# A change to a kernel

A Trainium2 kernel in raw Bass for eight cores. Each change is traced through the code before it is run; then its result is given, and at the end why.

## The inputs

From the reference program:

~~~python
D_MODEL = 1024
BATCH = 2
SEQ = 8192
DEPTH = 1
CHUNK = 64
N_LEFT_CHUNKS = 8
BAND = (N_LEFT_CHUNKS + 1) * CHUNK
MIX_WIDTH = D_MODEL
CONV_WIDTH = MIX_WIDTH // 2
ATTN_WIDTH = MIX_WIDTH - CONV_WIDTH
HEAD_DIM = 64
N_HEADS = ATTN_WIDTH // HEAD_DIM
CONV_KERNEL = 31
MAX_REL = 128
D_FF = 2816
FFN_CONV_KERNEL = 3
IN_COLS = 2 * CONV_WIDTH + 3 * ATTN_WIDTH
EPS = 1e-6
NEG_INF = -1e30
kernel_name = "chunk_causal_conformer_hybrid_block"
def setup_inputs(seed: int = 0) -> dict:
    key = jax.random.key(seed)
    ks = jax.random.split(key, 20)
    L = DEPTH
    nrm = jax.random.normal
    f32 = jnp.float32
    return {
        "x": nrm(ks[0], (BATCH, SEQ, D_MODEL), f32),
        "norm_mix_pre": 1.0 + 0.05 * nrm(ks[1], (L, D_MODEL), f32),
        "w_in": nrm(ks[2], (L, D_MODEL, IN_COLS), f32) * D_MODEL ** -0.5,
        "conv_dw_w": nrm(ks[3], (L, CONV_KERNEL, CONV_WIDTH), f32) * CONV_KERNEL ** -0.5,
        "conv_dw_b": 0.01 * nrm(ks[4], (L, CONV_WIDTH), f32),
        "conv_ln_g": 1.0 + 0.05 * nrm(ks[5], (L, CONV_WIDTH), f32),
        "conv_ln_b": 0.01 * nrm(ks[6], (L, CONV_WIDTH), f32),
        "rel_bias": 0.5 * nrm(ks[7], (L, N_HEADS, 2 * MAX_REL + 1), f32),
        "w_out": nrm(ks[8], (L, MIX_WIDTH, D_MODEL), f32) * MIX_WIDTH ** -0.5,
        "norm_mix_post": 1.0 + 0.05 * nrm(ks[9], (L, D_MODEL), f32),
        "norm_ffn_pre": 1.0 + 0.05 * nrm(ks[10], (L, D_MODEL), f32),
        "w_up": nrm(ks[11], (L, D_MODEL, 2 * D_FF), f32) * D_MODEL ** -0.5,
        "ffn_dw_w": nrm(ks[12], (L, FFN_CONV_KERNEL, 2 * D_FF), f32) * FFN_CONV_KERNEL ** -0.5,
        "ffn_dw_b": 0.01 * nrm(ks[13], (L, 2 * D_FF), f32),
        "w_down": nrm(ks[14], (L, D_FF, D_MODEL), f32) * D_FF ** -0.5,
        "norm_ffn_post": 1.0 + 0.05 * nrm(ks[15], (L, D_MODEL), f32),
    }
~~~

## The kernel

This version passes the check below. Parts that the changes do not touch are left out, as marked.

~~~python
import numpy as np
from contextlib import ExitStack
import concourse.bass as bass
import concourse.mybir as mybir
from concourse.bass_utils import run_bass_kernel_spmd
F32 = mybir.dt.float32
BF16 = mybir.dt.bfloat16
AF = mybir.ActivationFunctionType
ALU = mybir.AluOpType
D = 1024
NT = 21
NQ = 17
QC = NQ * 128
OWN = 2048
DFF = 2816
EPS = 1e-6
NB = 53200
GR = 128
FINE, FINE_END = 9216, 12288
NH = 260
NO = 257
class Sched:
    def __init__(self, nc, es):
        self.nc = nc
        self.es = es
        self.eng = {"pe": nc.tensor, "act": nc.scalar, "dve": nc.vector,
                    "pool": nc.gpsimd, "sp": nc.sync}
        self.sem = {e: es.enter_context(nc.semaphore("s_" + e)) for e in self.eng}
# ... lines 29 to 31 left out
        self.rd = {}
# ... lines 33 to 47 left out
        row = 16384 if name == "ps" else NB * 4
        off = (int(ap.offset) * esz) % row
        free = sorted([(s * esz, n) for s, n in dims[1:] if n > 1 and s != 0], reverse=True)
        runs = []
        def walk(o, d):
            span = sum(s * (n - 1) for s, n in d) + esz
            full = esz
            for s, n in d:
                full *= n
            if not d or full * 2 >= span or span <= 2 * GR:
                runs.append((o, o + span))
                return
            s, n = d[0]
            for i in range(n):
                walk(o + i * s, d[1:])
# ... lines 63 to 74 left out
    def _need(self, e, tok, out):
        if tok is None:
            return
        sem, name, val, peng = tok
        if peng == "pe" and e == "pe":
            return
        if self.known[e].get(name, 0) >= val:
            return
        cur = out.get(name)
        if cur is None or cur[2] < val:
            out[name] = tok
    def _emit_waits(self, e, need):
        kn = self.known[e]
        for name, tok in need.items():
            if kn.get(name, 0) >= tok[2]:
                continue
            self.eng[e].wait_ge(tok[0], tok[2])
            kn[name] = tok[2]
            for n, v in self.snap.get((name, tok[2]), {}).items():
                if kn.get(n, 0) < v:
                    kn[n] = v
# ... lines 96 to 110 left out
    def _record(self, tok, rc, wc):
        for c in rc:
            r = self.rd.get(c)
            if r is None:
                r = self.rd[c] = {}
            cur = r.get(tok[1])
            if cur is None or cur[2] < tok[2]:
                r[tok[1]] = tok
        for c in wc:
            self.wr[c] = tok
            self.rd[c] = {}
    def _cl(self, aps):
        out = []
        for a in aps:
            out += self.cells(a)
        return out
    def op(self, e, fn, reads=(), writes=()):
        rc, wc = self._cl(reads), self._cl(writes)
        self._deps(e, rc, wc)
        ins = fn(self.eng[e])
        self.cnt[e] += 1
        ins.then_inc(self.sem[e], 1)
        tok = (self.sem[e], "s_" + e, self.cnt[e], e)
        self.snap[(tok[1], tok[2])] = dict(self.known[e])
        self._record(tok, rc, wc)
        self.ninst[e] += 1
    def mm(self, fn, reads=(), writes=(), last=True):
        e = "pe"
        rc, wc = self._cl(reads), self._cl(writes)
        self._deps(e, rc, wc)
        ins = fn(self.eng[e])
        self.ninst[e] += 1
        tok = (self.sem[e], "s_pe", self.cnt[e] + 1, e)
        if last:
            self.cnt[e] += 1
            ins.then_inc(self.sem[e], 1)
            self.snap[(tok[1], tok[2])] = dict(self.known[e])
        self._record(tok, rc, wc)
    def dma(self, q, slot, fn, reads=(), writes=()):
        if slot not in self.dsem:
            self.dsem[slot] = [self.es.enter_context(self.nc.semaphore("d_" + slot)), 0]
        rc, wc = self._cl(reads), self._cl(writes)
        self._deps(q, rc, wc, self.dlast.get(slot))
        ins = fn(self.eng[q])
        ds = self.dsem[slot]
        ins.then_inc(ds[0], 16)
        ds[1] += 16
        tok = (ds[0], "d_" + slot, ds[1], None)
        self.dlast[slot] = tok
        self.snap[(tok[1], tok[2])] = dict(self.known[q])
        self._record(tok, rc, wc)
def cat(*lists):
    out = []
    for l in lists:
        out += list(l)
    return out
def build_program():
    nc = bass.Bass("TRN2", target_bir_lowering=False)
    dr = lambda name, shape, dt=F32, kind="ExternalInput": nc.dram_tensor(name, shape, dt, kind=kind).ap()
# ... lines 170 to 184 left out
    h1s = nc.dram_tensor("h1s", [OWN, D], F32).ap()
    scr1 = nc.dram_tensor("scr1", [4, 128, 8, NH], BF16).ap()
    scr2 = nc.dram_tensor("scr2", [4, 8, 128, 288], BF16).ap()
    with ExitStack() as es:
        S = Sched(nc, es)
        big = es.enter_context(nc.sbuf_tensor("big", [128, NB], F32))
        PS = es.enter_context(nc.psum_tensor("ps", [128, 8, 512], F32))
        def view(off, shape, dt):
            n = int(np.prod(shape))
            nb = n * (4 if dt == F32 else 2)
            assert off % 4 == 0 and nb % 4 == 0 and off + nb <= NB * 4, (off, nb)
            ap = big[:, off // 4:(off + nb) // 4]
            if dt != F32:
                ap = ap.bitcast(dt)
            if len(shape) == 2:
                ap = ap.rearrange("p (a b) -> p a b", a=shape[0])
            elif len(shape) == 3:
                ap = ap.rearrange("p (a b c) -> p a b c", a=shape[0], b=shape[1])
            return ap
        ident_f = view(0, [128], F32)
        ident_b = view(512, [128], BF16)
        smat = view(768, [128], BF16)
        gbA = view(1024, [1024], F32)
# ... lines 208 to 211 left out
        nh1 = view(10308, [1], F32)
        rden = view(10312, [8], F32)
        stat = view(10344, [448], F32)
        stat_i = [0]
        def newstat():
            i = stat_i[0]
            stat_i[0] += 1
            assert stat_i[0] <= 448
            return stat[:, i:i + 1]
        E = view(12288, [8, 1024], BF16)
        kT = view(28672, [4, 13 * 128], BF16)
        V1 = view(41984, [13, 8, 65], BF16)
        qT = [view(55552 + i * 4096, [4, 512], BF16) for i in range(2)]
        qh = view(63744, [4, 32], BF16)
        pT_ring = [view(64000 + i * 2048, [2, 512], BF16) for i in range(3)]
        attn_tok = view(70144, [4, 512], BF16)
        T = [view(64000 + i * 10240, [40, 16, 8], BF16) for i in range(2)]
        hin = view(84480, [4, 8, NH], BF16)
        cs = view(74240, [32, NO], BF16)
        attn_outT = view(90752, [4, QC], BF16)
        conv_outT = view(108160, [4, QC], BF16)
        hglu = view(108160, [4, 8, NH], BF16)
        cf = view(108160, [32, NO], F32)
        stage = view(125568, [4, 8, NO], BF16)
        mvr = [view(142080 + i * 1152, [NO], F32) for i in range(2)]
        cb_ring = [view(144384 + i * 1152, [2, NO], BF16) for i in range(3)]
        csq_ring = [view(147840 + i * 1152, [2, NO], BF16) for i in range(3)]
        etmp = [view(143360 + i * 2560, [640], F32) for i in range(3)]
        uT = {2: view(124800, [8, 512], BF16), 1: view(132992, [8, 128], BF16), 0: view(135040, [8, 512], BF16)}
        for i in range(3):
            uT[3 + i] = view(176256 + i * 8192, [8, 512], BF16)
        W_qkv = view(151680, [8, 1536], BF16)
        wsh = view(200832, [160, 8], BF16)
        mexp = view(203392, [16, 8], BF16)
        W_glu = view(12288, [8, 1024], BF16)
        xring = [view(28672 + i * 4096, [1024], F32) for i in range(4)]
# ... lines 248 to 258 left out
        NRING, PF = 8, 6
# ... lines 260 to 266 left out
        w_in_v = w_in_d.rearrange("(k p) c -> p k c", p=128)
        slot_of = lambda w: 12 if w == 0 else (w - 1) % 12
        psb = lambda b: PS[:, b, :]
        psb16 = lambda b: PS[:, b, :].bitcast(BF16)
        ring_i = [0]
        def nbank(n=6):
            i = ring_i[0] % n
            ring_i[0] += 1
            return i
        def rstd_from(ssq, out, n_feat):
            tmp = newstat()
            S.op("pool", lambda e: e.tensor_scalar(out=tmp, in0=ssq, scalar1=1.0 / n_feat, scalar2=EPS, op0=ALU.mult, op1=ALU.add),
                 [ssq], [tmp])
            S.op("pool", lambda e: e.tensor_tensor(out=out, in0=tmp, in1=nh1, op=ALU.pow), [tmp, nh1], [out])
# ... lines 281 to 284 left out
        def x_dma(w):
            i = pos[w] % 4
            S.dma("sp", "xt%d" % i, lambda e: e.dma_start(out=xring[i], in_=xw[w * 128:(w + 1) * 128, :]), [], [xring[i]])
        def s1a(w):
            i = pos[w] % 4
            xt, ub = xring[i], ubr[i]
            ssq, r = newstat(), newstat()
            S.op("act", lambda e: e.activation(out=junk1, in_=xt, func=AF.Square, accum_out=ssq), [xt], [junk1, ssq])
            rstd_from(ssq, r, D)
            S.op("dve", lambda e: e.scalar_tensor_tensor(out=ub, in0=xt, scalar=r, in1=gbA, op0=ALU.mult, op1=ALU.mult),
                 [xt, r, gbA], [ub])
        def s1b(w):
            ub = ubr[pos[w] % 4]
            pt = psb16(6 + pos[w] % 2)
            for k in range(8):
                S.mm(lambda e, k=k: e.transpose(out=pt[:, k * 128:(k + 1) * 128], in_=ub[:, k * 128:(k + 1) * 128], identity=ident_b),
                     [ub[:, k * 128:(k + 1) * 128], ident_b], [pt], last=(k == 7))
        def s1c(w):
            pt = psb16(6 + pos[w] % 2)
            g = grp_of(w)
            j = w - g0_of[g]
            dst = uT[g][:, :, j * 128:(j + 1) * 128]
            S.op("act", lambda e: e.copy(out=dst, in_=pt.rearrange("p (k t) -> p k t", k=8)), [pt], [dst])
        for w in order[:4]:
            x_dma(w)
        S.dma("act", "c_g0", lambda e: e.dma_start(out=gbA, in_=gvec_d[0:1, :].partition_broadcast(128)), [], [gbA])
        S.dma("act", "c_id", lambda e: e.dma_start(out=ident_f, in_=ident_d), [], [ident_f])
        S.op("pool", lambda e: e.memset(nh1, -0.5), [], [nh1])
        for k in range(8):
            S.dma("pool", "wg%d" % k, lambda e, k=k: e.dma_start(out=W_glu[:, k, :], in_=w_in_v[:, k, 0:1024]), [], [W_glu[:, k, :]])
        S.op("dve", lambda e: e.tensor_copy(out=ident_b, in_=ident_f), [ident_f], [ident_b])
        for w in order[:4]:
            s1a(w)
        for w in order[4:8]:
            x_dma(w)
        S.dma("act", "c_flag", lambda e: e.dma_start(out=flag, in_=flag_d), [], [flag])
        S.dma("act", "c_cvt", lambda e: e.dma_start(out=cvt, in_=cvt_d.rearrange("p (a b) -> p a b", a=3)), [], [cvt])
        S.dma("act", "c_fdw", lambda e: e.dma_start(out=fdw, in_=fdw_d.rearrange("p (a b) -> p a b", a=44)), [], [fdw])
        for w in order[:4]:
            s1b(w)
            s1c(w)
        for w in order[4:6]:
            s1a(w)
        nxt = [8, 6, 4, 4]
        def adv_dma():
            if nxt[0] < len(order):
                x_dma(order[nxt[0]])
                nxt[0] += 1
        def adv_a():
            if nxt[1] < len(order):
                s1a(order[nxt[1]])
                nxt[1] += 1
        def hookfn(lim):
            def f():
                if nxt[2] < lim:
                    w = order[nxt[2]]
                    nxt[2] += 1
                    s1b(w)
                    s1c(w)
                    adv_a()
                    adv_dma()
            return f
        def glu(g, hook, first=False):
            lo = 96 if g == 1 else 0
            N = 32 if g == 1 else 512
            n0 = 0 if g == 1 else 4 + 64 * (g - 2)
            nn = N // 8
            rhs = lambda k: uT[g][:, k, lo:lo + N]
            def fin(c, bg, bv):
                sg = sigr[c % 2][:, :N]
                S.op("act", lambda e: e.activation(out=sg, in_=psb(bg)[:, :N], func=AF.Sigmoid), [psb(bg)], [sg])
                dst = hglu[:, c, :, n0:n0 + nn]
                S.op("dve", lambda e: e.tensor_tensor(out=dst.rearrange("p s n -> p n s"), in0=psb(bv)[:, :N].rearrange("p (n s) -> p n s", s=8),
                                                      in1=sg.rearrange("p (n s) -> p n s", s=8), op=ALU.mult), [psb(bv), sg], [dst])
            def blk(col, b, ks):
                for k in ks:
                    S.mm(lambda e, k=k: e.matmul(psb(b)[:, :N], lhsT=W_glu[:, k, col:col + 128], rhs=rhs(k), start=(k == 0), stop=(k == 7)),
                         [W_glu[:, k, col:col + 128], rhs(k)], [psb(b)], last=(k == 7))
            cols = [((4 + c) * 128, c * 128) for c in range(4)]
            if first:
                banks = [nbank() for _ in range(6)]
                for k in range(8):
                    for j in range(6):
                        blk(cols[j // 2][j % 2], banks[j], [k])
                for c in range(3):
                    fin(c, banks[2 * c], banks[2 * c + 1])
                    hook()
                cs_ = [3]
            else:
                cs_ = [0, 1, 2, 3]
            for c in cs_:
                bg, bv = nbank(), nbank()
                blk(cols[c][0], bg, range(8))
                if g != 1:
                    hook()
                blk(cols[c][1], bv, range(8))
                fin(c, bg, bv)
                if c % 2 == 0 or g == 1:
                    hook()
                if g == 5:
                    S.dma("sp", "hst%d" % c, lambda e, c=c: e.dma_start(out=scr1[c], in_=hglu[:, c, :, :]), [hglu[:, c, :, :]], [("scr1", c)])
                    S.dma("sp", "hld%d" % c, lambda e, c=c: e.dma_start(
                        out=hin[:, c, :, :], in_=scr1[c].rearrange("(b c) s n -> (c s) b n", c=16)), [("scr1", c)], [hin[:, c, :, :]])
        def build_T(cc):
            dst = T[cc % 2]
            S.op("dve", lambda e: e.tensor_tensor(out=dst, in0=wsh[:, cc * 40:(cc + 1) * 40, :].unsqueeze(2).to_broadcast([128, 40, 16, 8]),
                                                  in1=mexp.unsqueeze(1).to_broadcast([128, 40, 16, 8]), op=ALU.mult), [wsh, mexp], [dst])
        glu(2, hookfn(9), first=True)
        for k in range(8):
            S.dma("pool", "wq%d" % k, lambda e, k=k: e.dma_start(out=W_qkv[:, k, :], in_=w_in_v[:, k, 1024:2560]), [], [W_qkv[:, k, :]])
        S.dma("pool", "c_wsh", lambda e: e.dma_start(out=wsh, in_=wsh_d.rearrange("p (a b) -> p a b", b=8)), [], [wsh])
        S.dma("pool", "c_mexp", lambda e: e.dma_start(out=mexp, in_=mexp_d.rearrange("p (a b) -> p a b", b=8)), [], [mexp])
        S.dma("pool", "c_smat", lambda e: e.dma_start(out=smat, in_=smat_d), [], [smat])
        glu(1, hookfn(9))
        while nxt[2] < 9:
            hookfn(9)()
        glu(3, hookfn(13))
        while nxt[2] < 13:
            hookfn(13)()
        glu(4, hookfn(17))
        while nxt[2] < 17:
            hookfn(17)()
        build_T(0)
        build_T(1)
        glu(5, hookfn(21))
        while nxt[2] < 21:
            hookfn(21)()
        S.op("pool", lambda e: e.memset(V1[:, :, :, 64:65], 1.0), [], [V1])
        for a, b in ((0, 4), (12, 13)):
            S.op("pool", lambda e, a=a, b=b: e.tensor_scalar(out=V1[:, a:b, :, 64:65], in0=V1[:, a:b, :, 64:65], scalar1=flag, scalar2=1e-30,
                                                             op0=ALU.mult, op1=ALU.max), [V1[:, a:b, :, 64:65], flag], [V1[:, a:b, :, 64:65]])
        def build_E(h):
            et = etmp[h % 3]
            S.dma("sp", "et%d" % (h % 3), lambda e: e.dma_start(out=et, in_=biasT_d[h]), [], [et])
            S.op("act", lambda e: e.activation(out=E[:, h, 0:640], in_=et, func=AF.Exp), [et], [E[:, h, 0:640]])
            S.op("pool", lambda e: e.tensor_copy(out=E[:, h, 640:1024], in_=E[:, h, 0:384]), [E[:, h, 0:384]], [E[:, h, 640:1024]])
        flip = [0, True]
        def evac(dst, src, eng=None):
            if eng is None:
                eng = ("dve", "act")[flip[0] % 2] if flip[1] else "dve"
                flip[0] += 1
            if eng == "act":
                S.op("act", lambda e: e.copy(out=dst, in_=src), [src], [dst])
            else:
                S.op("dve", lambda e: e.tensor_copy(out=dst, in_=src), [src], [dst])
        def proj(g, lo, N, col, bank):
            b = bank()
            for k in range(8):
                S.mm(lambda e, k=k: e.matmul(psb(b)[:, :N], lhsT=W_qkv[:, k, col:col + 128], rhs=uT[g][:, k, lo:lo + N], start=(k == 0), stop=(k == 7)),
                     [W_qkv[:, k, col:col + 128], uT[g][:, k, lo:lo + N]], [psb(b)], last=(k == 7))
            return b
        def qkv(g, bank, eng=None):
            nt = 1 if g == 1 else 4
            N = nt * 128
            w0 = g0_of[g]
            for c in range(4):
                b = proj(g, 0, N, 512 + c * 128, bank)
                if g == 0:
                    evac(kT[:, c, 12 * 128:13 * 128], psb(b)[:, 0:128], eng)
                    evac(kT[:, c, 0:384], psb(b)[:, 128:512], eng)
                else:
                    s = slot_of(w0) * 128
                    evac(kT[:, c, s:s + N], psb(b)[:, :N], eng)
                yield
            if g >= 1:
                for c in range(4):
                    if g == 1:
                        b = proj(g, 96, 32, c * 128, bank)
                        evac(qh[:, c, :], psb(b)[:, :32], eng)
                    else:
                        b = proj(g, 0, 512, c * 128, bank)
                        evac(qT[g % 2][:, c, :], psb(b)[:, :], eng)
                    yield
            if g == 4:
                S.op("pool", lambda e: e.memset(V1[:, 0:4, :, 64:65], 1.0), [], [V1[:, 0:4, :, 64:65]])
            for j in range(nt):
                b = bank()
                for k in range(8):
                    S.mm(lambda e, k=k: e.matmul(psb(b), lhsT=uT[g][:, k, j * 128:(j + 1) * 128], rhs=W_qkv[:, k, 1024:1536], start=(k == 0), stop=(k == 7)),
                         [W_qkv[:, k, 1024:1536], uT[g][:, k, j * 128:(j + 1) * 128]], [psb(b)], last=(k == 7))
                evac(V1[:, slot_of(w0 + j), :, 0:64], psb(b).rearrange("p (h d) -> p h d", h=8), eng)
                yield
        hcount = [0]
        for g in (0, 1, 2):
            for _ in qkv(g, nbank):
                hcount[0] += 1
                if hcount[0] % 3 == 0 and hcount[0] // 3 <= 8:
                    build_E(hcount[0] // 3 - 1)
        def conv_stats(u):
            for j in range(2):
                blk = 2 * u + j
                for bank, src in ((6, cb_ring[u % 3]), (7, csq_ring[u % 3])):
                    S.mm(lambda e, bank=bank, src=src, j=j: e.matmul(psb(bank)[:, :NO], lhsT=smat, rhs=src[:, j, :], start=(blk == 0), stop=(blk == 31)),
                         [smat, src[:, j, :]], [psb(bank)], last=(j == 1))
        for u in range(16):
            cc = u // 4
            if u % 4 == 0 and cc >= 2:
                build_T(cc)
            pr = u % 3
            for j in range(2):
                bl = (2 * u + j) % 8
                for m in range(5):
                    S.mm(lambda e, j=j, bl=bl, m=m: e.matmul(
                        PS[:, 2 * pr + j, (m // 4):NO], lhsT=T[cc % 2][:, bl * 5 + m, :, :].rearrange("p c r -> p (c r)"),
                        rhs=hin[:, cc, bl, (3 - m if m < 4 else 0):(3 - m + NO if m < 4 else NO - 1)], start=(m == 0), stop=(m == 4)),
                         [T[cc % 2][:, bl * 5 + m, :, :], hin[:, cc, bl, :]], [psb(2 * pr + j)], last=(j == 1 and m == 4))
            pp = PS[:, 2 * pr:2 * pr + 2, 0:NO]
            c2 = cf[:, 2 * u:2 * u + 2, :]
            S.op("dve", lambda e: e.tensor_tensor(out=c2, in0=pp, in1=cvt[:, 0, 2 * u:2 * u + 2].unsqueeze(2).to_broadcast([128, 2, NO]), op=ALU.add),
                 [pp, cvt], [c2])
            for j in range(2):
                S.op("act", lambda e, j=j: e.activation(out=csq_ring[u % 3][:, j, :], in_=PS[:, 2 * pr + j, 0:NO], func=AF.Square,
                                                        bias=cvt[:, 0, 2 * u + j:2 * u + j + 1]), [psb(2 * pr + j), cvt], [csq_ring[u % 3][:, j, :]])
            S.op("dve", lambda e: e.tensor_copy(out=cb_ring[u % 3], in_=c2), [c2], [cb_ring[u % 3]])
            if u >= 2:
                conv_stats(u - 2)
        conv_stats(14)
        conv_stats(15)
        mean, var = mvr
        S.op("act", lambda e: e.mul(out=mean, in_=psb(6)[:, :NO], mul=1.0 / 512), [psb(6)], [mean])
        S.op("dve", lambda e: e.tensor_tensor(out=var, in0=mean, in1=mean, op=ALU.mult), [mean], [var])
        S.op("dve", lambda e: e.scalar_tensor_tensor(out=var, in0=psb(7)[:, :NO], scalar=1.0 / 512, in1=var, op0=ALU.mult, op1=ALU.subtract),
             [psb(7), var], [var])
        S.op("dve", lambda e: e.tensor_scalar(out=var, in0=var, scalar1=0.0, scalar2=EPS, op0=ALU.max, op1=ALU.add), [var], [var])
        S.op("act", lambda e: e.activation(out=var, in_=var, func=AF.Ln), [var], [var])
        S.op("act", lambda e: e.activation(out=var, in_=var, func=AF.Exp, scale=-0.5), [var], [var])
        rstdv = var
        def center(q):
            z = cf[:, 4 * q:4 * q + 4, :]
            S.op("pool", lambda e: e.tensor_tensor(out=z, in0=z, in1=mean.unsqueeze(1).to_broadcast([128, 4, NO]), op=ALU.subtract), [z, mean], [z])
        def scale(q):
            z = cf[:, 4 * q:4 * q + 4, :]
            S.op("dve", lambda e: e.tensor_tensor(out=z, in0=z, in1=rstdv.unsqueeze(1).to_broadcast([128, 4, NO]), op=ALU.mult), [z, rstdv], [z])
        def silu(cc):
            for b in range(8 * cc, 8 * cc + 8):
                S.op("act", lambda e, b=b: e.activation(out=cs[:, b, :], in_=cf[:, b, :], func=AF.Silu, scale=cvt[:, 1, b:b + 1], bias=cvt[:, 2, b:b + 1]),
                     [cf[:, b, :], cvt], [cs[:, b, :]])
        def cs_store(cc):
            S.dma("sp", "cst%d" % cc, lambda e: e.dma_start(out=scr2[cc].rearrange("b q n -> q b n")[:, :, 0:NO], in_=cs[:, 8 * cc:8 * cc + 8, :]),
                  [cs[:, 8 * cc:8 * cc + 8, :]], [("scr2", cc)])
        def stage_ld(cc):
            S.dma("sp", "cld%d" % cc, lambda e: e.dma_start(out=stage[:, cc, :, :],
                                                            in_=scr2[cc].rearrange("b (c r) n -> (b c) r n", r=8)[:, :, 0:NO]),
                  [("scr2", cc)], [stage[:, cc, :, :]])
        def reorder(cc, g):
            src = stage[:, cc, :, 1 + 64 * g:65 + 64 * g]
            dst = conv_outT[:, cc, 128 + 512 * g:128 + 512 * (g + 1)]
            S.op("pool", lambda e: e.tensor_copy(out=dst.rearrange("p (n r) -> p r n", r=8), in_=src), [src], [dst])
        def reorder_h():
            S.op("pool", lambda e: e.memset(conv_outT[:, :, 0:126], 0.0), [], [conv_outT[:, :, 0:126]])
            S.op("pool", lambda e: e.tensor_copy(out=conv_outT[:, :, 126:128], in_=stage[:, :, 6:8, 0:1].rearrange("p c r n -> p c (r n)")),
                 [stage[:, :, 6:8, 0:1]], [conv_outT[:, :, 126:128]])
        hooks = {}
        def at(step, f, *a):
            hooks.setdefault(step, []).append(lambda: f(*a))
        for q in range(8):
            at(1 + q, center, q)
            at(4 + q, scale, q)
        SIL = 15
        for cc in range(4):
            at(SIL, silu, cc)
        for cc in range(4):
            at(SIL, cs_store, cc)
            at(SIL + 4 + cc, stage_ld, cc)
        at(SIL + 12, reorder_h)
        for g in range(4):
            for cc in range(4):
                at(SIL + 13 + g * 4 + cc, reorder, cc, g)
        QL = 32
        S.op("pool", lambda e: e.memset(attn_outT[:, :, 0:128 - QL], 0.0), [], [attn_outT[:, :, 0:128 - QL]])
        sp2 = [PS[:, 0:2, :], PS[:, 2:4, :]]
        obank = [psb(6), psb(7)]
        gen_i = [0]
        def gbank():
            gen_i[0] += 1
            return 4 + gen_i[0] % 2
        PACKS = [(4, [(0, 0, 1), (5, 1, 3)]), (3, [(1, 0, 2), (6, 2, 2)]), (2, [(2, 0, 3), (7, 3, 1)]), (1, [(3, 0, 4)]), (0, [(4, 0, 4)])]
        atok = lambda h: attn_tok[:, :, h * 64:(h + 1) * 64]
        for hp in range(4):
            pp = sp2[hp % 2]
            pT = pT_ring[hp % 3]
            for hh in range(2):
                p0 = hh * 64
                for j in range(5):
                    kk = slot_of(4 - j) * 128
                    S.mm(lambda e, hh=hh, p0=p0, j=j, kk=kk: e.matmul(pp[:, hh, j * QL:(j + 1) * QL], lhsT=kT[p0:p0 + 64, hp, kk:kk + 128],
                                                                      rhs=qh[p0:p0 + 64, hp, :], start=(j == 0), stop=(j == 4), skip_group_check=True),
                         [kT[:, hp, kk:kk + 128], qh[:, hp, :]], [pp[:, hh, :]], last=(j == 4 and hh == 1))
            px = pT[:, :, 0:5 * QL]
            S.op("act", lambda e: e.activation(out=px, in_=pp[:, :, 0:5 * QL], func=AF.Exp, scale=0.125), [pp], [px])
            ev = E[:, 2 * hp:2 * hp + 2, 0:640].rearrange("p h (j x) -> p h j x", x=128)[:, :, :, 128 - QL:128]
            px4 = px.rearrange("p h (j x) -> p h j x", x=QL)
            S.op("dve", lambda e: e.tensor_tensor(out=px4, in0=px4, in1=ev, op=ALU.mult), [px, E[:, 2 * hp:2 * hp + 2, 0:640]], [px])
            for hh in range(2):
                h = 2 * hp + hh
                for j in range(5):
                    S.mm(lambda e, hh=hh, h=h, j=j: e.matmul(obank[hh][0:QL, 0:65], lhsT=pT[:, hh, j * QL:(j + 1) * QL], rhs=V1[:, slot_of(4 - j), h, :],
                                                             start=(j == 0), stop=(j == 4), skip_group_check=True),
                         [px, V1[:, slot_of(4 - j), h, :]], [obank[hh]], last=(j == 4))
                rd = rden[0:QL, hh * 4:hh * 4 + 1]
                S.op("dve", lambda e, hh=hh, rd=rd: e.reciprocal(out=rd, in_=obank[hh][0:QL, 64:65]), [obank[hh]], [rden])
                S.op("dve", lambda e, hh=hh, rd=rd, h=h: e.tensor_tensor(out=attn_tok[0:QL, 0, h * 64:(h + 1) * 64], in0=obank[hh][0:QL, 0:64],
                                                                        in1=rd.to_broadcast([QL, 64]), op=ALU.mult),
                     [obank[hh], rden], [attn_tok[:, 0, h * 64:(h + 1) * 64]])
        b = gbank()
        for c in range(4):
            S.mm(lambda e, c=c: e.transpose(out=psb16(b)[:, c * QL:(c + 1) * QL], in_=attn_tok[0:QL, 0, c * 128:(c + 1) * 128],
                                            identity=ident_b[0:QL, 0:QL]), [attn_tok[:, 0, :], ident_b], [psb(b)], last=(c == 3))
        S.op("act", lambda e: e.copy(out=attn_outT[:, :, 128 - QL:128], in_=psb16(b)[:, 0:4 * QL].rearrange("p (c t) -> p c t", c=4)),
             [psb(b)], [attn_outT[:, :, 128 - QL:128]])
        def attention(g, filler, per, s0):
            n0 = g0_of[g]
            steps = [(hp, pk) for hp in range(4) for pk in range(5)]
            def fill(n):
                for _ in range(n):
                    next(filler, None)
            def score(si):
                hp, pk = steps[si]
                e0, segs = PACKS[pk]
                pp = sp2[si % 2]
                for hh in range(2):
                    p0 = hh * 64
                    o_ = 0
                    for x, (j, i0, ni) in enumerate(segs):
                        kk = slot_of(n0 - 4 + j) * 128
                        S.mm(lambda e, hh=hh, p0=p0, kk=kk, o_=o_, i0=i0, ni=ni, x=x: e.matmul(
                            pp[:, hh, o_:o_ + ni * 128], lhsT=kT[p0:p0 + 64, hp, kk:kk + 128], rhs=qT[g % 2][p0:p0 + 64, hp, i0 * 128:(i0 + ni) * 128],
                            start=(x == 0), stop=(x == len(segs) - 1), skip_group_check=True),
                             [kT[:, hp, kk:kk + 128], qT[g % 2][:, hp, i0 * 128:(i0 + ni) * 128]], [pp[:, hh, :]],
                             last=(hh == 1 and x == len(segs) - 1))
                        o_ += ni * 128
            def av(si):
                hp, pk = steps[si]
                e0, segs = PACKS[pk]
                pT = pT_ring[si % 3]
                for hh in range(2):
                    h = 2 * hp + hh
                    x = 0
                    for (j, i0, ni) in segs:
                        for i in range(i0, i0 + ni):
                            S.mm(lambda e, hh=hh, h=h, x=x, i=i, j=j: e.matmul(
                                obank[hh][:, i * 65:i * 65 + 65], lhsT=pT[:, hh, x * 128:(x + 1) * 128], rhs=V1[:, slot_of(n0 - 4 + j), h, :],
                                start=(pk == 0 and x == 0), stop=(pk == 4 and x == 3), skip_group_check=True),
                                 [pT[:, hh, x * 128:(x + 1) * 128], V1[:, slot_of(n0 - 4 + j), h, :]], [obank[hh]], last=(x == 3))
                            x += 1
                if pk == 4:
                    ov = PS[:, 6:8, 0:260].rearrange("p h (n d) -> p h n d", n=4)
                    rd = rden.rearrange("p (h n) -> p h n", h=2).unsqueeze(3)
                    S.op("dve", lambda e: e.reciprocal(out=rd, in_=ov[:, :, :, 64:65]), obank, [rden])
                    dst = attn_tok[:, :, 2 * hp * 64:(2 * hp + 2) * 64]
                    S.op("dve", lambda e: e.tensor_tensor(out=dst.rearrange("p n (h d) -> p h n d", h=2), in0=ov[:, :, :, 0:64],
                                                          in1=rd.to_broadcast([128, 2, 4, 64]), op=ALU.mult), cat(obank, [rden]), [dst])
            score(0)
            score(1)
            for si in range(20):
                hp, pk = steps[si]
                e0, segs = PACKS[pk]
                pp, pT = sp2[si % 2], pT_ring[si % 3]
                S.op("act", lambda e: e.activation(out=pT, in_=pp, func=AF.Exp, scale=0.125), [pp], [pT])
                S.op("dve", lambda e: e.tensor_tensor(out=pT, in0=pT, in1=E[:, 2 * hp:2 * hp + 2, e0 * 128:(e0 + 4) * 128], op=ALU.mult),
                     [pT, E[:, 2 * hp:2 * hp + 2, e0 * 128:(e0 + 4) * 128]], [pT])
                for f in hooks.pop(s0 + si, []):
                    f()
                if si + 2 < 20:
                    score(si + 2)
                flip[1] = not (g == 2 and si == SIL)
                fill(per(si))
                if si >= 1:
                    av(si - 1)
            av(19)
            fill(100)
            for n in range(4):
                b = gbank()
                for c in range(4):
                    S.mm(lambda e, c=c, n=n, b=b: e.transpose(out=psb16(b)[:, c * 128:(c + 1) * 128], in_=attn_tok[:, n, c * 128:(c + 1) * 128],
                                                              identity=ident_b), [attn_tok[:, n, c * 128:(c + 1) * 128], ident_b], [psb(b)], last=(c == 3))
                dst = attn_outT[:, :, (n0 + n - 4) * 128:(n0 + n - 3) * 128]
                S.op("dve", lambda e, b=b: e.tensor_copy(out=dst, in_=psb16(b)[:, 0:512].rearrange("p (c t) -> p c t", c=4)), [psb(b)], [dst])
        def per_a(si):
            return 8 if si == SIL else (1 if si < 4 else 0)
        def per_b(si):
            return 1 if si % 5 != 0 and si < 16 else 0
        attention(2, qkv(3, gbank), per_a, 0)
        attention(3, qkv(4, gbank), per_b, 20)
        attention(4, qkv(5, gbank), per_b, 40)
        w_out_v = w_out_d.rearrange("(k p) c -> p k c", p=128)
        for k in range(8):
            S.dma("pool", "wo%d" % k, lambda e, k=k: e.dma_start(out=W_out[:, k, :], in_=w_out_v[:, k, :]), [], [W_out[:, k, :]])
        S.dma("act", "c_g2", lambda e: e.dma_start(out=gbA, in_=gvec_d[2:3, :].partition_broadcast(128)), [], [gbA])
        S.dma("act", "c_g1", lambda e: e.dma_start(out=gbB, in_=gvec_d[1:2, :].partition_broadcast(128)), [], [gbB])
        attention(5, iter(()), lambda si: 0, 60)
        assert not hooks
        S.op("pool", lambda e: e.memset(u2T[:, :, 2050:2052], 0.0), [], [u2T[:, :, 2050:2052]])
        w_up_v = w_up_d.rearrange("(k p) c -> p k c", p=128)
        w_down_v = w_down_d.rearrange("(f p) c -> p f c", p=128)
        seq = [(H, j, iv) for H in range(2) for j in range(22) for iv in range(2)]
        def load_wup(si):
            H, j, iv = seq[si]
            cbk = (22 + j) if iv else j
            sl = si % NRING
            S.dma("pool", "wup%d" % sl, lambda e: e.dma_start(out=wring[sl], in_=w_up_v[:, :, cbk * 128:(cbk + 1) * 128]), [], [wring[sl]])
        pair = lambda i: 2 * ((i + 1) % 3)
        def a4_s0(i):
            w = i + 4
            xt = xt4[i % 3]
            S.dma("sp", "xu%d" % (i % 3), lambda e: e.dma_start(out=xt, in_=xw[w * 128:(w + 1) * 128, :]), [], [xt])
            for half in range(2):
                bk = pair(i) + half
                for k in range(8):
                    src = (conv_outT if k < 4 else attn_outT)[:, k % 4, i * 128:(i + 1) * 128]
                    S.mm(lambda e, k=k, half=half, src=src, bk=bk: e.matmul(psb(bk), lhsT=src, rhs=W_out[:, k, half * 512:(half + 1) * 512],
                                                                            start=(k == 0), stop=(k == 7)),
                         [src, W_out[:, k, half * 512:(half + 1) * 512]], [psb(bk)], last=(k == 7))
        def a4_s1(i):
            pp = PS[:, pair(i):pair(i) + 2, :]
            xt, h1 = xt4[i % 3], h1r4[i % 4]
            ssq, r = newstat(), newstat()
            S.op("act", lambda e: e.activation(out=junk4.rearrange("p (a b) -> p a b", a=2), in_=pp, func=AF.Square, accum_out=ssq), [pp], [junk4, ssq])
            rstd_from(ssq, r, D)
            for half in range(2):
                hs = slice(half * 512, (half + 1) * 512)
                S.op("dve", lambda e, half=half, hs=hs: e.scalar_tensor_tensor(out=h1[:, hs], in0=pp[:, half, :], scalar=r, in1=gbB[:, hs],
                                                                               op0=ALU.mult, op1=ALU.mult), [psb(pair(i) + half), r, gbB[:, hs]], [h1[:, hs]])
            S.op("dve", lambda e: e.tensor_tensor(out=h1, in0=h1, in1=xt, op=ALU.add), [h1, xt], [h1])
        def a4_s2(i):
            h1, ub = h1r4[i % 4], ub4[i % 2]
            if i >= 1:
                S.dma("sp", "h1w%d" % (i % 4), lambda e: e.dma_start(out=h1s[(i - 1) * 128:i * 128, :], in_=h1), [h1], [("h1s", i - 1)])
            ssq, r = newstat(), newstat()
            S.op("act", lambda e: e.activation(out=junk4, in_=h1, func=AF.Square, accum_out=ssq), [h1], [junk4, ssq])
            rstd_from(ssq, r, D)
            S.op("dve", lambda e: e.scalar_tensor_tensor(out=ub, in0=h1, scalar=r, in1=gbA, op0=ALU.mult, op1=ALU.mult), [h1, r, gbA], [ub])
        def a4_s2b(i):
            ub = ub4[i % 2]
            pt = psb16(6 + i % 2)
            for k in range(8):
                S.mm(lambda e, k=k: e.transpose(out=pt[:, k * 128:(k + 1) * 128], in_=ub[:, k * 128:(k + 1) * 128], identity=ident_b),
                     [ub, ident_b], [pt], last=(k == 7))
        def a4_s3(i):
            pt = psb16(6 + i % 2)
            ptv = pt.rearrange("p (k t) -> p k t", k=8)
            if i >= 1:
                dst = u2T[:, :, 2 + (i - 1) * 128:2 + i * 128]
                S.op("act", lambda e: e.copy(out=dst, in_=ptv), [pt], [dst])
            else:
                S.op("act", lambda e: e.activation(out=u2T[:, :, 0:2], in_=ptv[:, :, 126:128], func=AF.Identity, scale=flag), [pt, flag], [u2T[:, :, 0:2]])
        def a4_iter(t):
            if 0 <= t - 5 < NQ:
                a4_s3(t - 5)
            if 0 <= t - 4 < NQ:
                a4_s2b(t - 4)
            if 0 <= t - 3 < NQ:
                a4_s2(t - 3)
            if 0 <= t - 1 < NQ:
                a4_s1(t - 1)
            if t < NQ:
                a4_s0(t)
# ... lines 742 to 747 left out
        PU = [PS[:, 3 * i:3 * i + 3, :] for i in range(2)]
        PD = PS[:, 6:8, :]
# ... lines 750 to 833 left out
_CACHE = {}
# ... lines 835 to 843 left out
    c16, s, cc, b, m, r = np.ogrid[0:16, 0:8, 0:4, 0:8, 0:5, 0:8]
# ... lines 845 to 847 left out
    wsh = np.ascontiguousarray(np.where(ok, w[np.clip(30 - d, 0, 30), ch], f32(0.0)), dtype=f32).reshape(128, 1280)
    q = np.arange(128)
    mexp = (q[:, None] // 8 == q[None, :] // 8).astype(f32)
# ... lines 851 to 891 left out
~~~

## The check

Each version is built for the chip and then run in the instruction-level simulator with its race detector on. The run must end, and the outputs must be finite and agree with the reference within bounds. A version can fail by a data race, a semaphore race, a deadlock, NaN or inf, wrong values, a read of memory that it has not written, or a refusal by the build. The simulator fills memory that was never written with NaN and refuses most reads of bytes that still belong to an earlier tile. The race detector takes semaphore waits and drains, with what follows from them, as order. Queue order serves between TensorE's matmuls and transposes, except in the row-tile case below; on another engine it does not order a compute instruction's write after an earlier compute instruction's read, whatever the distance. It also counts as data races, when nothing orders them, two engines on one PSUM bank and 32-partition quadrant, reads included; two matmuls from different row tiles of one tiling mode into one bank and quadrant; and two Pool instructions in which different Q7 cores both read or both write the same 16 partitions, the cores being counted from each operand's start partition. A wait on an engine's compute instruction covers its earlier compute instructions. Most reads of SBUF or PSUM bytes last written under another tensor's name are refused, padding included.

## Change 1, to the kernel above

~~~diff
--- before.py
+++ after.py
@@ -225,7 +225,7 @@
         qh = view(63744, [4, 32], BF16)
         pT_ring = [view(64000 + i * 2048, [2, 512], BF16) for i in range(3)]
         attn_tok = view(70144, [4, 512], BF16)
-        T = [view(64000 + i * 10240, [40, 16, 8], BF16) for i in range(2)]
+        T = [view(64000 + i * 5120, [20, 16, 8], BF16) for i in range(4)]
         hin = view(84480, [4, 8, NH], BF16)
         cs = view(74240, [32, NO], BF16)
         attn_outT = view(90752, [4, QC], BF16)
@@ -325,7 +325,7 @@
             s1c(w)
         for w in order[4:6]:
             s1a(w)
-        nxt = [8, 6, 4, 4]
+        nxt = [8, 6, 4, 0]
         def adv_dma():
             if nxt[0] < len(order):
                 x_dma(order[nxt[0]])
@@ -343,6 +343,10 @@
                     s1c(w)
                     adv_a()
                     adv_dma()
+                    if nxt[3] < 8:
+                        k = nxt[3]
+                        nxt[3] += 1
+                        S.dma("pool", "wq%d" % k, lambda e: e.dma_start(out=W_qkv[:, k, :], in_=w_in_v[:, k, 1024:2560]), [], [W_qkv[:, k, :]])
             return f
         def glu(g, hook, first=False):
             lo = 96 if g == 1 else 0
@@ -386,12 +390,10 @@
                     S.dma("sp", "hld%d" % c, lambda e, c=c: e.dma_start(
                         out=hin[:, c, :, :], in_=scr1[c].rearrange("(b c) s n -> (c s) b n", c=16)), [("scr1", c)], [hin[:, c, :, :]])
         def build_T(cc):
-            dst = T[cc % 2]
-            S.op("dve", lambda e: e.tensor_tensor(out=dst, in0=wsh[:, cc * 40:(cc + 1) * 40, :].unsqueeze(2).to_broadcast([128, 40, 16, 8]),
-                                                  in1=mexp.unsqueeze(1).to_broadcast([128, 40, 16, 8]), op=ALU.mult), [wsh, mexp], [dst])
+            dst = T[cc % 4]
+            S.op("dve", lambda e: e.tensor_tensor(out=dst, in0=wsh[:, cc * 20:(cc + 1) * 20, :].unsqueeze(2).to_broadcast([128, 20, 16, 8]),
+                                                  in1=mexp.unsqueeze(1).to_broadcast([128, 20, 16, 8]), op=ALU.mult), [wsh, mexp], [dst])
         glu(2, hookfn(9), first=True)
-        for k in range(8):
-            S.dma("pool", "wq%d" % k, lambda e, k=k: e.dma_start(out=W_qkv[:, k, :], in_=w_in_v[:, k, 1024:2560]), [], [W_qkv[:, k, :]])
         S.dma("pool", "c_wsh", lambda e: e.dma_start(out=wsh, in_=wsh_d.rearrange("p (a b) -> p a b", b=8)), [], [wsh])
         S.dma("pool", "c_mexp", lambda e: e.dma_start(out=mexp, in_=mexp_d.rearrange("p (a b) -> p a b", b=8)), [], [mexp])
         S.dma("pool", "c_smat", lambda e: e.dma_start(out=smat, in_=smat_d), [], [smat])
@@ -404,8 +406,8 @@
         glu(4, hookfn(17))
         while nxt[2] < 17:
             hookfn(17)()
-        build_T(0)
-        build_T(1)
+        for q in range(4):
+            build_T(q)
         glu(5, hookfn(21))
         while nxt[2] < 21:
             hookfn(21)()
@@ -418,15 +420,24 @@
             S.dma("sp", "et%d" % (h % 3), lambda e: e.dma_start(out=et, in_=biasT_d[h]), [], [et])
             S.op("act", lambda e: e.activation(out=E[:, h, 0:640], in_=et, func=AF.Exp), [et], [E[:, h, 0:640]])
             S.op("pool", lambda e: e.tensor_copy(out=E[:, h, 640:1024], in_=E[:, h, 0:384]), [E[:, h, 0:384]], [E[:, h, 640:1024]])
-        flip = [0, True]
+        flip = [0, True, False]
+        pend = []
         def evac(dst, src, eng=None):
             if eng is None:
                 eng = ("dve", "act")[flip[0] % 2] if flip[1] else "dve"
                 flip[0] += 1
-            if eng == "act":
-                S.op("act", lambda e: e.copy(out=dst, in_=src), [src], [dst])
+            def go():
+                if eng == "act":
+                    S.op("act", lambda e: e.copy(out=dst, in_=src), [src], [dst])
+                else:
+                    S.op("dve", lambda e: e.tensor_copy(out=dst, in_=src), [src], [dst])
+            if flip[2]:
+                pend.append(go)
             else:
-                S.op("dve", lambda e: e.tensor_copy(out=dst, in_=src), [src], [dst])
+                go()
+        def flush():
+            while pend:
+                pend.pop(0)()
         def proj(g, lo, N, col, bank):
             b = bank()
             for k in range(8):
@@ -478,16 +489,15 @@
                          [smat, src[:, j, :]], [psb(bank)], last=(j == 1))
         for u in range(16):
             cc = u // 4
-            if u % 4 == 0 and cc >= 2:
-                build_T(cc)
             pr = u % 3
             for j in range(2):
                 bl = (2 * u + j) % 8
+                bt = (2 * u + j) % 4
                 for m in range(5):
-                    S.mm(lambda e, j=j, bl=bl, m=m: e.matmul(
-                        PS[:, 2 * pr + j, (m // 4):NO], lhsT=T[cc % 2][:, bl * 5 + m, :, :].rearrange("p c r -> p (c r)"),
+                    S.mm(lambda e, j=j, bl=bl, bt=bt, m=m: e.matmul(
+                        PS[:, 2 * pr + j, (m // 4):NO], lhsT=T[u // 2 % 4][:, bt * 5 + m, :, :].rearrange("p c r -> p (c r)"),
                         rhs=hin[:, cc, bl, (3 - m if m < 4 else 0):(3 - m + NO if m < 4 else NO - 1)], start=(m == 0), stop=(m == 4)),
-                         [T[cc % 2][:, bl * 5 + m, :, :], hin[:, cc, bl, :]], [psb(2 * pr + j)], last=(j == 1 and m == 4))
+                         [T[u // 2 % 4][:, bt * 5 + m, :, :], hin[:, cc, bl, :]], [psb(2 * pr + j)], last=(j == 1 and m == 4))
             pp = PS[:, 2 * pr:2 * pr + 2, 0:NO]
             c2 = cf[:, 2 * u:2 * u + 2, :]
             S.op("dve", lambda e: e.tensor_tensor(out=c2, in0=pp, in1=cvt[:, 0, 2 * u:2 * u + 2].unsqueeze(2).to_broadcast([128, 2, NO]), op=ALU.add),
@@ -496,6 +506,8 @@
                 S.op("act", lambda e, j=j: e.activation(out=csq_ring[u % 3][:, j, :], in_=PS[:, 2 * pr + j, 0:NO], func=AF.Square,
                                                         bias=cvt[:, 0, 2 * u + j:2 * u + j + 1]), [psb(2 * pr + j), cvt], [csq_ring[u % 3][:, j, :]])
             S.op("dve", lambda e: e.tensor_copy(out=cb_ring[u % 3], in_=c2), [c2], [cb_ring[u % 3]])
+            if u % 2 == 1 and u // 2 + 4 < 8:
+                build_T(u // 2 + 4)
             if u >= 2:
                 conv_stats(u - 2)
         conv_stats(14)
@@ -540,7 +552,7 @@
         for q in range(8):
             at(1 + q, center, q)
             at(4 + q, scale, q)
-        SIL = 15
+        SIL = 18
         for cc in range(4):
             at(SIL, silu, cc)
         for cc in range(4):
@@ -560,38 +572,51 @@
             return 4 + gen_i[0] % 2
         PACKS = [(4, [(0, 0, 1), (5, 1, 3)]), (3, [(1, 0, 2), (6, 2, 2)]), (2, [(2, 0, 3), (7, 3, 1)]), (1, [(3, 0, 4)]), (0, [(4, 0, 4)])]
         atok = lambda h: attn_tok[:, :, h * 64:(h + 1) * 64]
-        for hp in range(4):
-            pp = sp2[hp % 2]
-            pT = pT_ring[hp % 3]
+        htok = view(203648, [512], BF16)
+        def halo_score(hp):
+            b = gbank()
+            px = pT_h[hp % 2]
             for hh in range(2):
                 p0 = hh * 64
                 for j in range(5):
                     kk = slot_of(4 - j) * 128
-                    S.mm(lambda e, hh=hh, p0=p0, j=j, kk=kk: e.matmul(pp[:, hh, j * QL:(j + 1) * QL], lhsT=kT[p0:p0 + 64, hp, kk:kk + 128],
-                                                                      rhs=qh[p0:p0 + 64, hp, :], start=(j == 0), stop=(j == 4), skip_group_check=True),
-                         [kT[:, hp, kk:kk + 128], qh[:, hp, :]], [pp[:, hh, :]], last=(j == 4 and hh == 1))
-            px = pT[:, :, 0:5 * QL]
-            S.op("act", lambda e: e.activation(out=px, in_=pp[:, :, 0:5 * QL], func=AF.Exp, scale=0.125), [pp], [px])
+                    S.mm(lambda e, hh=hh, p0=p0, j=j, kk=kk, b=b: e.matmul(
+                        psb(b)[:, hh * 5 * QL + j * QL:hh * 5 * QL + (j + 1) * QL], lhsT=kT[p0:p0 + 64, hp, kk:kk + 128], rhs=qh[p0:p0 + 64, hp, :],
+                        start=(hh == 0 and j == 0), stop=(hh == 1 and j == 4), skip_group_check=True),
+                         [kT[:, hp, kk:kk + 128], qh[:, hp, :]], [psb(b)], last=(j == 4 and hh == 1))
+            S.op("act", lambda e: e.activation(out=px, in_=psb(b)[:, 0:10 * QL], func=AF.Exp, scale=0.125), [psb(b)], [px])
+            px4 = px.rearrange("p (h j x) -> p h j x", h=2, x=QL)
             ev = E[:, 2 * hp:2 * hp + 2, 0:640].rearrange("p h (j x) -> p h j x", x=128)[:, :, :, 128 - QL:128]
-            px4 = px.rearrange("p h (j x) -> p h j x", x=QL)
             S.op("dve", lambda e: e.tensor_tensor(out=px4, in0=px4, in1=ev, op=ALU.mult), [px, E[:, 2 * hp:2 * hp + 2, 0:640]], [px])
+        def halo_av(hp):
+            b = gbank()
+            px = pT_h[hp % 2]
             for hh in range(2):
                 h = 2 * hp + hh
                 for j in range(5):
-                    S.mm(lambda e, hh=hh, h=h, j=j: e.matmul(obank[hh][0:QL, 0:65], lhsT=pT[:, hh, j * QL:(j + 1) * QL], rhs=V1[:, slot_of(4 - j), h, :],
-                                                             start=(j == 0), stop=(j == 4), skip_group_check=True),
-                         [px, V1[:, slot_of(4 - j), h, :]], [obank[hh]], last=(j == 4))
-                rd = rden[0:QL, hh * 4:hh * 4 + 1]
-                S.op("dve", lambda e, hh=hh, rd=rd: e.reciprocal(out=rd, in_=obank[hh][0:QL, 64:65]), [obank[hh]], [rden])
-                S.op("dve", lambda e, hh=hh, rd=rd, h=h: e.tensor_tensor(out=attn_tok[0:QL, 0, h * 64:(h + 1) * 64], in0=obank[hh][0:QL, 0:64],
-                                                                        in1=rd.to_broadcast([QL, 64]), op=ALU.mult),
-                     [obank[hh], rden], [attn_tok[:, 0, h * 64:(h + 1) * 64]])
-        b = gbank()
-        for c in range(4):
-            S.mm(lambda e, c=c: e.transpose(out=psb16(b)[:, c * QL:(c + 1) * QL], in_=attn_tok[0:QL, 0, c * 128:(c + 1) * 128],
-                                            identity=ident_b[0:QL, 0:QL]), [attn_tok[:, 0, :], ident_b], [psb(b)], last=(c == 3))
-        S.op("act", lambda e: e.copy(out=attn_outT[:, :, 128 - QL:128], in_=psb16(b)[:, 0:4 * QL].rearrange("p (c t) -> p c t", c=4)),
-             [psb(b)], [attn_outT[:, :, 128 - QL:128]])
+                    S.mm(lambda e, hh=hh, h=h, j=j, b=b: e.matmul(
+                        psb(b)[0:QL, hh * 65:hh * 65 + 65], lhsT=px[:, (hh * 5 + j) * QL:(hh * 5 + j + 1) * QL], rhs=V1[:, slot_of(4 - j), h, :],
+                        start=(hh == 0 and j == 0), stop=(hh == 1 and j == 4), skip_group_check=True),
+                         [px, V1[:, slot_of(4 - j), h, :]], [psb(b)], last=(j == 4 and hh == 1))
+            ov = psb(b)[0:QL, 0:130].rearrange("p (h d) -> p h d", h=2)
+            rd = rdh[0:QL, :]
+            S.op("dve", lambda e: e.reciprocal(out=rd.unsqueeze(2), in_=ov[:, :, 64:65]), [psb(b)], [rd])
+            dst = htok[0:QL, 2 * hp * 64:(2 * hp + 2) * 64]
+            S.op("dve", lambda e: e.tensor_tensor(out=dst.rearrange("p (h d) -> p h d", h=2), in0=ov[:, :, 0:64],
+                                                  in1=rd.unsqueeze(2).to_broadcast([QL, 2, 64]), op=ALU.mult), [psb(b), rd], [dst])
+        def halo_out():
+            b = gbank()
+            for c in range(4):
+                S.mm(lambda e, c=c: e.transpose(out=psb16(b)[:, c * QL:(c + 1) * QL], in_=htok[0:QL, c * 128:(c + 1) * 128],
+                                                identity=ident_b[0:QL, 0:QL]), [htok, ident_b], [psb(b)], last=(c == 3))
+            dst = attn_outT[:, :, 128 - QL:128]
+            S.op("dve", lambda e: e.tensor_copy(out=dst, in_=psb16(b)[:, 0:4 * QL].rearrange("p (c t) -> p c t", c=4)), [psb(b)], [dst])
+        pT_h = [view(204672 + i * 640, [10 * QL], BF16) for i in range(2)]
+        rdh = view(12256, [2], F32)
+        for hp in range(4):
+            at(3 + 2 * hp, halo_score, hp)
+            at(4 + 2 * hp, halo_av, hp)
+        at(13, halo_out)
         def attention(g, filler, per, s0):
             n0 = g0_of[g]
             steps = [(hp, pk) for hp in range(4) for pk in range(5)]
@@ -647,10 +672,14 @@
                     f()
                 if si + 2 < 20:
                     score(si + 2)
+                flush()
                 flip[1] = not (g == 2 and si == SIL)
+                flip[2] = True
                 fill(per(si))
+                flip[2] = False
                 if si >= 1:
                     av(si - 1)
+            flush()
             av(19)
             fill(100)
             for n in range(4):
~~~

### Trace

1. Hunks in order.
 - `T` becomes four views of [20,16,8] BF16 from byte 64000.
 - `nxt[3]` starts at 0. The hook issues one `wq` DMA per advance, and the old loop of eight goes.
 - `build_T` builds 20-row quarters; `build_T(0..3)` run before `glu(5)`.
 - `evac` may defer into `pend`; `flush` is new.
 - The conv loop indexes `T[u // 2 % 4]` with `bt`, and refills after odd `u`.
 - `SIL` goes from 15 to 18.
 - The halo becomes `halo_score`, `halo_av` and `halo_out`, hooked at steps 3 to 13 on banks 4/5, with `htok`, `pT_h` and `rdh` new.
 - `attention` gets `flush()` calls and sets `flip[2]` around `fill`.

2. `T` space: 20·16·8·2 = 5120 bytes, and 64000 + 4·5120 = 84480, the old end and the start of `hin`. Index check: the old row was `cc*40 + bl*5 + m`. The new row is (u//2)·20 + bt·5 + m.
 - u=0: blocks 0,1, quarter 0, bt 0,1.
 - u=5: blocks 10,11, quarter 2, bt 2,3, row 50 + m for block 10; the old form gives 40 + 2·5 + m = 50 + m.
 - u=15: blocks 30,31, quarter 7, T[3], bt 2,3, last row 159 of 160.
 All agree.

3. Refill: does `build_T(u // 2 + 4)` destroy rows still needed? u=1 writes T[0], last read by u=0,1 and next by u=8 as quarter 4. u=7 writes T[3] as quarter 7, last read by u=6,7 and next by u=14. The operation lists `[dst]` as a write, and the matmuls list their T rows as reads, so the scheduler sees both. `_deps` is left out, but its inputs are complete. This closes on `if u % 2 == 1 and u // 2 + 4 < 8`.

4. `wq` DMAs: do all eight go out before `qkv(0)`? `glu(2, first=True)` calls the hook three times in the first loop and once for c=3, so `nxt[2]` goes 4 to 8 and k=0..3 are issued. `glu(1)` advances once to 9, k=4. `glu(3)` advances up to 13, k=5,6,7. `k` is local to each call of `f`, and `fn` is called at once inside `S.dma`. All eight precede `qkv(0)`.

5. New SBUF views. `mexp` ends at 203392 + 256 = 203648, where `htok` starts; `htok` takes 1024 bytes to 204672, and the two `pT_h` end at 205952, below 212800. `rdh` is 12256..12264; `stat` ends at 10344 + 1792 = 12136 and `E` starts at 12288. Views in the left-out lines are not known, though every view is of one tensor `big`, so no other name arises. `htok[0:QL]` is written by four `halo_av` calls at steps 4, 6, 8, 10, before `halo_out` at 13 reads it.

6. Halo inputs: can the filler overwrite them? The halo reads slots of tiles 0..4: 12, 0, 1, 2, 3. In attention(2) the filler `qkv(3)` writes tiles 9..12, slots 8..11. `qkv(4)` writes slots 0..3 only from step 20. `qh` is written by `qkv(1)` alone. No clash.

7. `halo_score` in PSUM. Before, the target was `pp[:, hh, j * QL:(j + 1) * QL]`, so hh=0 and hh=1 wrote different banks. Now it is `psb(b)[:, hh * 5 * QL + j * QL:...]`: both halves go to one bank, columns 0..159 and 160..319.
 - Is that only an accumulation-flag matter? `start=(hh == 0 and j == 0)` clears the bits once; later writes find clear columns and overwrite. As values, in order, this is sound.
 - Does order hold? hh=0 has `lhsT=kT[0:64, ...]`, a 64-row contraction starting at partition 0; hh=1 has `kT[64:128, ...]`, starting at 64. The Trainium skill's tensor-engine page takes the row position from where the operands start in SBUF, so these are two row tiles of one tiling mode. Both have 128 output partitions, so all four quadrants are shared.
 - The PSUM page states that different row tiles may not access one bank at the same time and that software must synchronise them. It reports error 1004 or wrong sums when they do.
 - Is there a wait between hh=0, j=4 and hh=1, j=0? `last=(j == 4 and hh == 1)` gives no increment at the end of hh=0, and `_need` returns at `if peng == "pe" and e == "pe": return`. No ACT or DVE operation lies between them. So nothing orders the two streams: with b=4 or 5, five writes of row tile 0 are followed directly by five of row tile 64.
 This is a data race, met first at `at(3 + 2 * hp, halo_score, hp)` for hp=0, step 3 of attention(2).

8. Main scores for comparison: `pp[:, hh, o_:o_ + ni * 128]` in `score` still gives each half its own bank, so that path is not affected. `halo_av` contracts over all 128 partitions (`px`, `V1`), so both hh there are in one row position. Its one-start scheme covers disjoint columns 0..64 and 65..129 and is sound.

9. Deferred evacuation: how many can pend on two banks? Steps 0..3 fill one each, K for c=0..3. At step 3, step 2's pending bank is one of 4/5 and `halo_score` takes the other through `gbank`; then `flush` runs. Step 4 with `halo_av` is alike. That part holds.
 At step 18, `per_a` returns 8 because `si == SIL`. With `flip[2] = True`, eight projections alternate over banks 4 and 5, and every `go` is appended to `pend` without being emitted. The third projection overwrites the first's bank; the tracker sees only PE after PE and adds no wait. `flush` at step 19 then reads the last two V results for all eight, so `qT[1]` and six of the eight evacuations in all get the wrong data. The values are finite but wrong in group 3's queries and V rows.

10. Other hook moves. `silu` at 18 follows `scale(7)` at 11, and `cs_store` stays with it. The last reorder is at 18 + 13 + 15 = 46, below 80, so `assert not hooks` holds. `cs` ends at 74240 + 16448 = 90688, below `attn_outT` at 90752.

11. Weighing. Two faults stand. Step 7's unordered row tiles in one bank are certain from the instruction stream and come at step 3 of attention(2). Step 9's lost projections arise at step 18 and show only in the output comparison. The first met is the data race between the two halves of `halo_score`; the forecast is a race report on PSUM, with wrong values behind it.

Verdict before the run: it fails with a data race (chance of passing: 2 in 100).

### Result

The version failed with a data race.

~~~text
PsumBankConflict: PSUM bank conflict (core 0): PE WRITE(ps) and the earlier PE WRITE(ps) both use PSUM bank 4, partitions 0-31, and nothing orders them: the earlier instruction is PE instruction #1005 and engine PE is only synchronized with PE instructions through #974. PSUM collision: two Tensor Engine matmuls from different row tiles (stationary operands at SBUF partitions 0 and 64, tiling mode 64x128) write the same PSUM bank quadrant (partitions 0-127 and 0-127) without ordering. The PE array runs different row tiles of one tiling mode concurrently; on trn2 this is NRT error 1004 (PSUM_COLLISION) at 4 or more fp32 columns per matmul and silently wrong sums at 1-2 columns.
Prior Instruction I-1995 :  PE Matmult out=[dt.float32@ps_set+2176:[[4096, 128], [1, 32]]] in=[dt.bfloat16@big_set+31872:[[106400, 64], [1, 32]], dt.bfloat16@big_set+15872:[[106400, 64], [1, 128]]] start_tensor_calc=False stop_tensor_calc=False tile_size=(64, 128) tile_position=(0, 0) 
Current Instruction I-1996 :  PE Matmult out=[dt.float32@ps_set+2208:[[4096, 128], [1, 32]]] in=[dt.bfloat16@big_set+6841472:[[106400, 64], [1, 32]], dt.bfloat16@big_set+6824320:[[106400, 64], [1, 128]]] start_tensor_calc=False stop_tensor_calc=False tile_size=(64, 128) tile_position=(64, 0) 
~~~

## Why change 1 failed

Another version passed the same check. Against the failing version (the hunks that bear on the fault; 2 others are left out):

~~~diff
--- before.py
+++ after.py
@@ -566,25 +567,28 @@
         S.op("pool", lambda e: e.memset(attn_outT[:, :, 0:128 - QL], 0.0), [], [attn_outT[:, :, 0:128 - QL]])
         sp2 = [PS[:, 0:2, :], PS[:, 2:4, :]]
         obank = [psb(6), psb(7)]
-        gen_i = [0]
         def gbank():
             gen_i[0] += 1
-            return 4 + gen_i[0] % 2
+            b = 4 + gen_i[0] % 2
+            while any(x[0] == b for x in pend):
+                pend.pop(0)[1]()
+            return b
         PACKS = [(4, [(0, 0, 1), (5, 1, 3)]), (3, [(1, 0, 2), (6, 2, 2)]), (2, [(2, 0, 3), (7, 3, 1)]), (1, [(3, 0, 4)]), (0, [(4, 0, 4)])]
         atok = lambda h: attn_tok[:, :, h * 64:(h + 1) * 64]
         htok = view(203648, [512], BF16)
         def halo_score(hp):
-            b = gbank()
+            gbank(), gbank()
             px = pT_h[hp % 2]
             for hh in range(2):
                 p0 = hh * 64
                 for j in range(5):
                     kk = slot_of(4 - j) * 128
-                    S.mm(lambda e, hh=hh, p0=p0, j=j, kk=kk, b=b: e.matmul(
-                        psb(b)[:, hh * 5 * QL + j * QL:hh * 5 * QL + (j + 1) * QL], lhsT=kT[p0:p0 + 64, hp, kk:kk + 128], rhs=qh[p0:p0 + 64, hp, :],
-                        start=(hh == 0 and j == 0), stop=(hh == 1 and j == 4), skip_group_check=True),
-                         [kT[:, hp, kk:kk + 128], qh[:, hp, :]], [psb(b)], last=(j == 4 and hh == 1))
-            S.op("act", lambda e: e.activation(out=px, in_=psb(b)[:, 0:10 * QL], func=AF.Exp, scale=0.125), [psb(b)], [px])
+                    S.mm(lambda e, hh=hh, p0=p0, j=j, kk=kk: e.matmul(
+                        psb(4 + hh)[:, j * QL:(j + 1) * QL], lhsT=kT[p0:p0 + 64, hp, kk:kk + 128], rhs=qh[p0:p0 + 64, hp, :],
+                        start=(j == 0), stop=(j == 4), skip_group_check=True),
+                         [kT[:, hp, kk:kk + 128], qh[:, hp, :]], [psb(4 + hh)], last=(j == 4))
+            ph = PS[:, 4:6, 0:5 * QL]
+            S.op("act", lambda e: e.activation(out=px.rearrange("p (h x) -> p h x", h=2), in_=ph, func=AF.Exp, scale=0.125), [psb(4), psb(5)], [px])
             px4 = px.rearrange("p (h j x) -> p h j x", h=2, x=QL)
             ev = E[:, 2 * hp:2 * hp + 2, 0:640].rearrange("p h (j x) -> p h j x", x=128)[:, :, :, 128 - QL:128]
             S.op("dve", lambda e: e.tensor_tensor(out=px4, in0=px4, in1=ev, op=ALU.mult), [px, E[:, 2 * hp:2 * hp + 2, 0:640]], [px])
~~~

`halo_score` takes one bank with `b = gbank()` and writes both heads of a pair into `psb(b)`. At `hh=0` the stationary operand is `kT[0:64]`, at `hh=1` it is `kT[64:128]`, so two row tiles of the 64x128 mode share one bank and all four quadrants.

The fillers of steps 0, 1 and 2 move `gen_i` to 3, and the first `halo_score`, at step 3, gets bank 4. I-1995 writes ps+2176 = 2048+128, which is `hh=0, j=4`. I-1996 writes 2208 = 2048+160, which is `hh=1, j=0`. `_need` returns for a PE token on PE, and `last` was true only at the end of `hh=1`, so no wait lies between them. The rule is on the skill's PSUM page and in the message: queue order does not cover different row tiles.

In the earlier passing kernel the same score products went to `pp[:, hh, ...]`, one bank per head. The repair restores this with `psb(4 + hh)`, and `gbank(), gbank()` drains pending evacuations of both banks first. That is a cure: no bank is shared by the two row tiles. A chip would be harmed too: the PSUM page measures error 1004 at four or more fp32 columns, and each of these matmuls writes 32.

The trace in hindsight. Step 7 decided it, naming the two halves, the missing wait and the first hook; the message confirms the pair and fixes its "b=4 or 5" as bank 4. 

Step 9's second fault, eight deferred evacuations over banks 4 and 5, follows from the printed code but was not run, since the race stopped the version first. The passing version does not have it: `gbank` there pops `pend` until nothing waits on the bank it hands out. Step 3 rests partly on `_deps`, which is left out, and step 5 on unprinted views; the printed hunk of the passing version keeps the `htok` line, and its pass shows no fault from it in the simulator, while its `T` lines are not printed.

To carry over. When a change packs outputs that had separate PSUM banks into one, check the SBUF start partitions of the stationary operands: half-height matmuls starting at 0 and 64 are different row tiles, and TensorE queue order does not make one bank safe for both.
